# A change to a kernel

A Trainium2 kernel in raw Bass. Each change is traced through the code before it is run; then its result is given, and at the end why.

## The inputs

From the reference program:

~~~python
D_MODEL = 1024
BATCH = 1
SEQ = 256
DEPTH = 1
D_MIX = D_MODEL
HEAD_DIM = 64
SB_HEADS = 8
SB_WIDTH = SB_HEADS * HEAD_DIM
SG_HEADS = 8
SG_WIDTH = SG_HEADS * HEAD_DIM
D_IN = 3 * SB_WIDTH + 2 * SG_WIDTH
CHUNK = 128
Q_BLOCK = 128
N_GROUPS = 4
EXPERTS_PER_GROUP = 8
TOP_K = 2
D_EXPERT = 512
EPS = 1e-6
D_CONV = D_MODEL
CONV_A_WIDTH = 31
D_RNN = 1536
N_RNN_HEADS = 16
RNN_HEAD_DIM = D_RNN // N_RNN_HEADS
CONV_B_WIDTH = 4
LRU_C = 8.0
D_FF = 4 * D_MODEL
SPLITS = (D_CONV, D_CONV, D_RNN, D_RNN, D_MODEL, D_MODEL)
D_IN_2 = sum(SPLITS)
_drawn_inputs = setup_inputs
def setup_inputs(seed=0):
    out = dict(first_inputs(seed))
    for name, value in second_inputs(seed + 1).items():
        if name != "x":
            out[name + "_2"] = value
    return out
def setup_inputs(seed=0):
    import zlib
    import numpy as np
    out = dict(_drawn_inputs(seed))
    spreads = {}
    factors = {'sg_norm_g': 16.353,
     'b_spatial': 3.195,
     'sb_out_norm_g': 3.114,
     'sg_out_norm_g': 4.006,
     'b_router_group': 16.848,
     'b_router_expert': 22.877,
     'g_mix_2': 4.595,
     'conv_a_b_2': 14.82,
     'ln_g_2': 57.09,
     'ln_b_2': 54.663,
     'b_rg_a_2': 28.069,
     'b_rg_x_2': 51.592,
     'g_mlp_2': 10.375,
     'g_final_2': 23.217,
     'ffn_norm_g': 4.118,
     'b_in_2': 3.745,
     'conv_b_b_2': 3.859}
    for name, (base, spread) in spreads.items():
        noise = np.random.default_rng([zlib.crc32(name.encode()), seed]).standard_normal(out[name].shape)
        drawn = base * np.exp(spread * noise) if base else spread * noise
        out[name] = __import__('jax').numpy.asarray(drawn.astype(out[name].dtype))
    for name, factor in factors.items():
        out[name] = (out[name] * factor).astype(out[name].dtype)
    return out
~~~

## The kernel

This version passes the check below. Parts that the changes do not touch are left out, as marked.

~~~python
from contextlib import ExitStack
import numpy as np
import concourse.bass as bass
from concourse import mybir
F32 = mybir.dt.float32
F32R = mybir.dt.float32r
I32 = mybir.dt.int32
ALU = mybir.AluOpType
ACT = mybir.ActivationFunctionType
AX_X = mybir.AxisListType.X
P = 128
T = 256
TT = T // P
D = 1024
KC = D // P
# ... lines 16 to 19 left out
EXPERTS = GROUPS * EXPERTS_PER_GROUP
D_EXPERT = 512
SLOTS = 32
EVEN, ODD = (1, 2, 3), (4, 5, 0)
STRIPS = P // SLOTS
PACK = 4
PACKS = EXPERTS // PACK
# ... lines 27 to 32 stand in the diff
IN1_BLOCKS = 5
IN1_ORDER = [3, 4, 2, 0, 1]
IN1_HALVES, IN1_HI = 2 * IN1_BLOCKS, 3
VUG_HALVES = 6
# ... lines 37 to 64 left out
B_COMB, B_GATE, B_DOWN, B_TURN, B_GATHER = 0, 2, 4, 6, 7
V_BIN, V_CAB, V_LNG, V_LNB, V_CBB, V_BRA, V_BRX, V_LAM = 0, 56, 64, 72, 80, 92, 104, 116
def build(nc, A, out):
    ctx = ExitStack()
    with ctx:
        def sb(name, shape, dt=F32):
            return ctx.enter_context(nc.sbuf_tensor(name, shape, dt))
        def sem(name):
            return ctx.enter_context(nc.semaphore(name))
# ... lines 74 to 76 left out
        slot = [mem[:, s * SLOT_FLOATS:(s + 1) * SLOT_FLOATS] for s in range(RING)]
# ... lines 78 to 92 left out
        X = sb("X", [P, TT, D])
        HN = sb("HN", [P, TT, KC, P])
        hn_at = nc.sbuf_base - 4 * TT * D
        HT = sb("HT", [P, KC, T])
        ht_at = nc.sbuf_base - 4 * TT * D
        ident = sb("ident", [P, P])
# ... lines 99 to 103 left out
        before = masks[:, 3, :]
        upto = masks[:, 4, :]
        maskbias = masks[:, 5, :]
        eps = sb("eps", [P, 1])
        iota_i = sb("iota_i", [P, SLOTS], I32)
        iota_s = sb("iota_s", [P, SLOTS])
        gains = sb("gains", [P, 5, KC])
        G_ATTN, G_MIX, G_FFN, G_MIX2, G_MLP2 = range(5)
        VEC = sb("VEC", [P, P])
# ... lines 113 to 118 left out
        ss = sb("ss", [P, 16])
        rstd = sb("rstd", [P, 16])
        sp8 = sb("sp8", [P, 4, RC])
        extra_row = sb("extra_row", [1, 5, 16])
        extra_i = sb("extra_i", [1, 5, 16], I32)
        order_i = sb("order_i", [1, EXPERTS + 1], I32)
        first_rank = sb("first_rank", [P, 16])
        rank_iota = sb("rank_iota", [P, SLOTS])
        PS = ctx.enter_context(nc.psum_tensor("PS", [P, 8, 512], F32))
# ... lines 128 to 139 left out
        HG = mem[:, a0 + D:a0 + 3 * D].rearrange("p (a d) -> p a d", a=TT)
        third_at = aend - 3 * SLOT_FLOATS
# ... lines 142 to 145 left out
        routed, combine, rank = c(TT, EXPERTS), c(TT, EXPERTS), c(TT, EXPERTS)
        sel, selw = c(TT, P), c(TT, P)
        XG = c(KC, P)
        CT = c(T)
# ... lines 150 to 155 stand in the diff
        UP = c(KC, PAD + T)
# ... lines 157 to 210 left out
        loaded = [sem(f"loaded{s}") for s in range(RING)]
# ... lines 212 to 218 stand in the diff
        split_norms = ("attn", "mix", "mix2", "mlp2")
# ... lines 220 to 226 left out
        consts = sem("consts")
# ... lines 228 to 235 stand in the diff
        tables_turned, tables_ready = sem("tables_turned"), sem("tables_ready")
# ... lines 237 to 245 left out
        extra_ready = sem("extra_ready")
        sel_ready, gath_ps, xg_ready = sem("sel_ready"), sem("gath_ps"), sem("xg_ready")
        ct_ps, ct_ready = sem("ct_ps"), sem("ct_ready")
# ... lines 249 to 257 stand in the diff
        z_ps, z_bank_free = sem("z_ps"), sem("z_bank_free")
# ... lines 259 to 295 left out
        L_A, L_O, L_F = 4, 6, 8
        late += [wa_d[:, :, BLOCK * n:BLOCK * (n + 1)] for n in range(2)]
        late += [wo_d[:, :, BLOCK * n:BLOCK * (n + 1)] for n in range(2)]
        for half in range(2):
            late += [w1_d[:, :, BLOCK * n:BLOCK * (n + 1)] for n in range(4 * half, 4 * half + 4)]
            late += [w2_d[:, 4 * n:4 * n + 4, :] for n in range(4 * half, 4 * half + 4)]
        LATE_UNITS, LATE_DVE = 12, 0
        U_A, U_O = 4, 8
# ... lines 304 to 337 left out
        def _(sp):
# ... lines 339 to 375 left out
            def load_expert(w, places, signals):
                for d, to, signal in zip((wg_d, wu_d), places, signals):
                    sp.dma_start(to, d[bass.ds(w, 1)].rearrange("e p n -> p (e n)")).then_inc(signal, 16)
            def load_down(w, place, signal):
                sp.dma_start(place.rearrange("p (k n) -> p k n", n=D), wd_d[bass.ds(w, 1)].rearrange("e p k n -> p (e k) n")).then_inc(signal, 16)
            first, second = ([(slot[s], loaded[s]) for s in slots] for slots in (EVEN, ODD))
            third = [(mem[:, third_at + n * SLOT_FLOATS:third_at + (n + 1) * SLOT_FLOATS], third_loaded) for n in range(3)]
            def load_gate_up(w, where):
                load_expert(w, [p for p, _ in where[0:2]], [q for _, q in where[0:2]])
            sp.wait_ge(*in1_used(3))
            sp.wait_ge(*in1_used(5))
# ... lines 387 to 393 stand in the diff
            sp.wait_ge(out1_ps, 4)
            load_gate_up(0, second)
            sp.wait_ge(out1_ps, 8)
            load_down(0, *second[2])
            sp.wait_ge(gu_done, 1)
            load_gate_up(3, second)
# ... lines 400 to 406 stand in the diff
                    load_gate_up(w, where)
                    sp.wait_ge(down_done, 2 * pair + (i - 1))
                    load_down(w, *where[2])
            def load_z(n):
                if n >= RAW:
                    sp.wait_ge(z_ps, 2 * (n - RAW + 1))
# ... lines 413 to 439 stand in the diff
                if n < 2:
# ... lines 441 to 445 left out
                rows_, width = src.shape[1], src.shape[2]
# ... lines 447 to 455 left out
            def link(ins):
                done[0] += 1
                ins.then_inc(pool_chain, 1)
                pool.wait_ge(pool_chain, done[0])
# ... lines 460 to 529 left out
        def _(act):
            done = [0]
            def link(ins):
                done[0] += 1
                ins.then_inc(act_chain, 1)
                act.wait_ge(act_chain, done[0])
            act.dma_start(gains[:, G_ATTN, :], vec(A["attn_norm_g"][0])).then_inc(gain_loaded, 16)
            def add_squares(rows_, col, scratch):
# ... lines 538 to 544 stand in the diff
                rms(name, col, TT, D)
            def split_hT(name):
                for n in range(4):
                    tt, ks = n // 2, slice(4 * (n % 2), 4 * (n % 2) + 4)
                    act.wait_ge(hT_ready, hT_count(name, n))
                    nc.scalar.activation(HT_hi[:, tt, ks, :], HT[:, ks, tt * P:(tt + 1) * P], ACT.Copy).then_inc(hT_hi_ready, 1)
# ... lines 551 to 628 left out
            def turn_combine(pack):
                act.wait_ge(ct_ps, pack + 1)
                act.wait_ge(comb_ps, 4 * pack + 1)
                nc.scalar.activation(CT, PS[:, B_GATHER, 0:T], ACT.Copy).then_inc(ct_ready, 1)
            def gate(e, i):
                act.wait_ge(gu_done, e + 1)
                nc.scalar.activation(silu[:, i % 2, :], PS[:, B_GATE + i % 2, 0:P], ACT.Silu).then_inc(silu_ready, 1)
            def hidden_turned(e, i):
                act.wait_ge(hidT_ps, e + 1)
                nc.scalar.activation(hidT[:, i % 2, :], PS[:, B_TURN, 0:P], ACT.Copy).then_inc(hidT_ready, 1)
            def collect(e, i):
                act.wait_ge(down_done, e + 1)
                for j in range(2):
# ... lines 642 to 648 stand in the diff
                gate(e + 1, 1)
                for i in range(PACK):
# ... lines 651 to 654 left out
            def split_half(n):
                act.wait_ge(raw_loaded[n % RAW], 16 * (n // RAW + 1))
# ... lines 657 to 677 stand in the diff
            for tt in range(TT):
                act.wait_ge(gained, tt + 1)
                ins = nc.scalar.activation(square, HG[:, tt, :], ACT.Square, accum_out=ss[:, 12 + tt:13 + tt])
                if tt == 0:
# ... lines 682 to 688 stand in the diff
            def take_z(n):
# ... lines 690 to 816 left out
        def _(dve):
            done = [0]
            def link(ins):
                done[0] += 1
# ... lines 821 to 827 stand in the diff
            def plain(v):
                return v.rearrange("p (q k) -> p q k", k=KC)
            def normalise(name, col):
# ... lines 831 to 837 stand in the diff
                if name == "mix":
# ... lines 839 to 841 left out
                for n in range(4):
                    tt, half = n // 2, n % 2
                    dve.wait_ge(turned, 4 * norms.index(name) + n + 1)
# ... lines 845 to 922 left out
            inverse_rms("mix", 4, 2 * TT)
# ... lines 924 to 930 stand in the diff
            lam = VEC[:, V_LAM:V_LAM + RC]
# ... lines 932 to 996 left out
            def select(first, e0, n_experts, w):
                rk, cb = rank[:, :, e0], combine[:, :, e0]
                for tt in range(TT):
                    one = sel[:, tt, 0:n_experts * SLOTS].rearrange("p (e s) -> p e s", e=n_experts)
                    two = selw[:, tt, 0:n_experts * SLOTS].rearrange("p (e s) -> p e s", e=n_experts)
                    link(nc.vector.tensor_tensor(one, rk[:, tt].unsqueeze(2).broadcast_to((P, n_experts, SLOTS)),
                                                 first.unsqueeze(1).broadcast_to((P, n_experts, SLOTS)), ALU.is_equal))
# ... lines 1004 to 1015 stand in the diff
                dve.wait_ge(silu_ready, e + 1)
                nc.vector.tensor_tensor(hid[:, i % 2, :], silu[:, i % 2, :], PS[:, B_GATE + i % 2, P:2 * P], ALU.mult).then_inc(hid_ready, 1)
            def collect(e, i):
                dve.wait_ge(down_done, e + 1)
                for j in range(2, 4):
                    ins = nc.vector.tensor_copy(Y[SLOTS * i:SLOTS * (i + 1), D_STRIP * j:D_STRIP * (j + 1)],
                                                PS[SLOTS * j:SLOTS * (j + 1), B_DOWN + i % 2, 0:D_STRIP])
                ins.then_inc(y_dve, 1)
            def add_pack(pack):
                for n in range(4):
                    half, tt = slice((n // 2) * BLOCK, (n // 2 + 1) * BLOCK), n % 2
                    dve.wait_ge(comb_ps, 4 * pack + (n + 2))
                    nc.vector.tensor_tensor(X[:, tt, half], X[:, tt, half], PS[:, B_COMB + n % 2, :], ALU.add).then_inc(comb_free, 1)
            def select_loop(base, first, e0, n_experts):
                rk, cb = rank[:, :, e0], combine[:, :, e0]
                for tt in range(TT):
                    one = sel[:, tt, 0:n_experts * SLOTS].rearrange("p (e s) -> p e s", e=n_experts)
                    nc.vector.tensor_tensor(one, rk[:, tt].unsqueeze(2).broadcast_to((P, n_experts, SLOTS)),
                                            first.unsqueeze(1).broadcast_to((P, n_experts, SLOTS)), ALU.is_equal).then_inc(sel_made, 1)
                dve.wait_ge(sel_made, base + TT)
                for tt in range(TT):
                    one = sel[:, tt, 0:n_experts * SLOTS].rearrange("p (e s) -> p e s", e=n_experts)
                    two = selw[:, tt, 0:n_experts * SLOTS].rearrange("p (e s) -> p e s", e=n_experts)
                    ins = nc.vector.tensor_tensor(two, one, cb[:, tt].unsqueeze(2).broadcast_to((P, n_experts, SLOTS)), ALU.mult)
                ins.then_inc(sel_ready, 1)
            def plan_extra_tiles():
                dve.wait_ge(count_ps, 1)
                link(nc.vector.tensor_copy(extra_f[:, 0, :], PS[0:1, B_COMB, 0:EXPERTS]))
                place_row, over_row, last_row, order_row = iota_s[0:1, :], extra_f[:, 4, :], extra_f[:, 5, 0:1], extra_f[:, 6, :]
# ... lines 1045 to 1076 stand in the diff
                link(nc.vector.memset(extra_f[:, 2, :], 1.0))
                link(nc.vector.tensor_tensor_scan(extra_f[:, 3, :], extra_f[:, 2, :], extra_f[:, 1, :], 0.0, ALU.mult, ALU.add))
# ... lines 1079 to 1086 left out
                link(nc.vector.tensor_reduce(extra_row[:, 2, :], extra_cmp[:, :, :], AX_X, ALU.max))
# ... lines 1088 to 1100 stand in the diff
                dve.wait_ge(first_ready, 1)
            def expert_pack(pack):
# ... lines 1103 to 1106 left out
                dve.wait_ge(gath_ps, 2 * pack + 2)
# ... lines 1108 to 1120 left out
            expert_pack(0)
# ... lines 1122 to 1161 stand in the diff
            inverse_rms("first", 10, TT)
# ... lines 1163 to 1165 left out
            nc.vector.tensor_tensor(ss[:, 12:14], ss[:, 12:14], r1, ALU.mult).then_inc(mix2_in, 1)
# ... lines 1167 to 1173 stand in the diff
            dve.sem_inc(z_bank_free, Z_BANKS)
# ... lines 1175 to 1331 left out
            for n in range(4):
                dve.wait_ge(w2_used, MLP_W2)
                half = slice((n % 2) * BLOCK, (n % 2 + 1) * BLOCK)
                nc.vector.tensor_copy(X[:, n // 2, half], PS[:, 2 * (n % 2) + n // 2, :]).then_inc(x4_ready, 1)
            inverse_rms("last", 0, TT)
            for tt in range(TT):
                nc.vector.scalar_tensor_tensor(fin[:, tt, :], X[:, tt, :], rstd[:, tt:tt + 1], g_last[:, :], ALU.mult, ALU.mult).then_inc(fin_ready, 1)
        @block.tensor
        def _(pe):
            def turn_rows(name):
# ... lines 1342 to 1348 stand in the diff
            def three_passes(dst, terms, start, stop):
# ... lines 1350 to 1464 left out
            def gather(pack):
                pe.wait_ge(sel_ready, pack + 1)
                pe.wait_ge(ct_ready, pack)
                for r in range(2):
# ... lines 1469 to 1473 left out
                    ins.then_inc(gath_ps, 1)
                pe.wait_ge(xg_ready, 2 * pack + 2)
# ... lines 1476 to 1501 stand in the diff
                pe.wait_ge(ct_ready, pack + 1)
                for n in range(4):
                    half, tt = n // 2, n % 2
                    pe.wait_ge(comb_free, 4 * pack + (n + 1))
                    nc.tensor.matmul(PS[:, B_COMB + n % 2, :], CT[:, tt * P:(tt + 1) * P], Y[:, half * BLOCK:(half + 1) * BLOCK],
                                     start=True, stop=True).then_inc(comb_ps, 1)
            def place(pack, i, part):
                if isinstance(pack, int) and pack == 0 and i < 3:
                    if i == 2:
                        return third_at + part * SLOT_FLOATS, (third_loaded, 16 * 3)
# ... lines 1512 to 1529 stand in the diff
                    nc.tensor.matmul(PS[:, n, :], ident[:, :], X[:, tt, half * BLOCK:(half + 1) * BLOCK], start=True, stop=False,
                                     skip_group_check=True)
            gather(0)
            pe.sem_inc(comb_ps, 1)
# ... lines 1534 to 1544 left out
            def first_ranks():
                pe.wait_ge(extra_ready, 1)
                nc.tensor.matmul(PS[:, B_COMB + 1, 0:16], ones[0:1, :], extra_row[0:1, 2, :], start=True, stop=True).then_inc(first_ps, 1)
                pe.wait_ge(first_ready, 1)
            expert_pack(0)
            with pe.Fori(1, PACKS - 1) as pack:
# ... lines 1551 to 1595 stand in the diff
                for h in range(IN2_GROUP):
# ... lines 1597 to 1712 left out
~~~

## The check

Each version is built for the chip and then run in the instruction-level simulator with its race detector on. The run must end, and the outputs must be finite and agree with the reference within bounds. A version can fail by a data race, a semaphore race, a deadlock, NaN or inf, wrong values, a read of memory that it has not written, or a refusal by the build. The simulator fills memory that was never written with NaN and refuses most reads of bytes that still belong to an earlier tile.

## Change 1, to the kernel above

~~~diff
--- before.py
+++ after.py
@@ -27,6 +27,7 @@
 F_STRIP = D_EXPERT // STRIPS
 D_STRIP = D // STRIPS
 EXTRA_MAX = 2 * T // SLOTS - 1
+OVER_AT = EXPERTS - PACK
 BLOCK = 512
 SLOT_FLOATS = KC * BLOCK
 RING = 6
@@ -150,6 +151,10 @@
         silu, hid, hidT = c(2, P), c(2, P), c(2, P)
         extra_f, extra_cmp = c(8, EXPERTS)[0:1], c(16, EXPERTS)[0:1]
         swap = c(4, TT, 1)
+        spare = HT[:, :, :].rearrange("p k t -> p (k t)")
+        over_Y, over_CT = spare[0:SLOTS, 0:D], spare[0:SLOTS, D:D + T]
+        over_X = spare[:, D + T:D + 2 * T].rearrange("p (k s) -> p k s", k=KC)
+        over_silu, over_hid, over_hidT = (spare[:, D + 2 * T + n * P:D + 2 * T + (n + 1) * P] for n in range(3))
         b2_at = 4 * SLOT_FLOATS
         c = carver(b2_at, aend)
         Z = c(ZC - KC, T)
@@ -212,7 +217,7 @@
         third_loaded = sem("third_loaded")
         gained, gained_squares, mix2_in = sem("gained"), sem("gained_squares"), sem("mix2_in")
         swapped = sem("swapped")
-        extra_loaded = [sem(f"extra_loaded{s}") for s in range(3)]
+        over_loaded = sem("over_loaded")
         raw_loaded = [sem(f"raw_loaded{s}") for s in range(RAW)]
         late_loaded = [sem(f"late_loaded{s}") for s in range(4)]
         z_hi_ready, z_rest_ready = sem("z_hi_ready"), sem("z_rest_ready")
@@ -228,8 +233,8 @@
         pool_chain, dve_chain, act_chain = sem("pool_chain"), sem("dve_chain"), sem("act_chain")
         qz_ready = sem("qz_ready")
         norms = ["attn", "mix", "ffn", "mix2", "mlp2"]
-        rms_ready = {n: sem(f"rms_ready_{n}") for n in norms + ["vg", "first", "last"]}
-        rows = {n: sem(f"rows_{n}") for n in norms}
+        rms_ready, rms_order = sem("rms_ready"), ("attn", "vg", "mix", "ffn", "first", "mix2", "mlp2", "last")
+        rows, rows_before = sem("rows"), {"attn": 0, "mix": TT, "ffn": 3 * TT, "mix2": 4 * TT, "mlp2": 5 * TT}
         turned = sem("turned")
         hT_ready = sem("hT_ready")
         wsp_turned, wspT_ready = sem("wsp_turned"), sem("wspT_ready")
@@ -249,9 +254,14 @@
         gu_done, silu_ready, hid_ready = sem("gu_done"), sem("silu_ready"), sem("hid_ready")
         hidT_ps, hidT_ready, down_done = sem("hidT_ps"), sem("hidT_ready"), sem("down_done")
         y_act, y_dve, comb_ps = sem("y_act"), sem("y_dve"), sem("comb_ps")
+        over_picked, over_sel, over_gath = sem("over_picked"), sem("over_sel"), sem("over_gath")
+        over_x_ready, over_ct = sem("over_x_ready"), sem("over_ct")
+        over_gu, over_gated, over_hid_ready = sem("over_gu"), sem("over_gated"), sem("over_hid_ready")
+        over_turned, over_hidT_ready, over_down_done = sem("over_turned"), sem("over_hidT_ready"), sem("over_down_done")
+        over_y, over_comb, over_added, over_finished = sem("over_y"), sem("over_comb"), sem("over_added"), sem("over_finished")
         moe_done, comb_free = sem("moe_done"), sem("comb_free")
         x2_ready = sem("x2_ready")
-        sel_made, first_ps, first_ready, slot_ranks = sem("sel_made"), sem("first_ps"), sem("first_ready"), sem("slot_ranks")
+        sel_made, first_ps, first_ready = sem("sel_made"), sem("first_ps"), sem("first_ready")
         tap_step, short_step = [sem(f"tap_step{i}") for i in range(2)], [sem(f"short_step{i}") for i in range(2)]
         w2_used = sem("w2_used")
         lru_square, lru_root, var_in, var_root = sem("lru_square"), sem("lru_root"), sem("var_in"), sem("var_root")
@@ -387,7 +397,7 @@
             load_gate_up(1, first)
             sp.wait_ge(*in1_used(7))
             load_down(1, *first[2])
-            sp.wait_ge(rows["mix"], 2 * TT)
+            sp.wait_ge(rows, rows_before["ffn"])
             sp.wait_ge(tables_turned, 1)
             load_gate_up(2, third)
             load_down(2, *third[2])
@@ -400,7 +410,7 @@
             sp.wait_ge(down_done, 1)
             load_down(3, *second[2])
             sp.wait_ge(extra_ready, 1)
-            with sp.Fori(2, EXPERTS // 2) as pair:
+            with sp.Fori(2, OVER_AT // 2) as pair:
                 for i, where in enumerate((first, second)):
                     w = sp.value_load(order_i[0:1, bass.ds(2 * pair + i, 1)], min_val=0, max_val=EXPERTS - 1)
                     sp.wait_ge(gu_done, 2 * pair + (i - 1))
@@ -413,27 +423,48 @@
                 h = IN2_ORDER[n]
                 sp.dma_start(z_raw(n).rearrange("p (k n) -> p k n", n=HALF),
                              w_in2[:, :, h * HALF:(h + 1) * HALF]).then_inc(raw_loaded[n % RAW], 16)
+            def placed(p):
+                return sp.value_load(order_i[0:1, p:p + 1], min_val=0, max_val=EXPERTS - 1)
+            w = placed(OVER_AT)
+            load_gate_up(w, third)
+            load_down(w, *third[2])
+            w = placed(OVER_AT + 1)
+            sp.wait_ge(gu_done, OVER_AT)
+            load_gate_up(w, second)
+            sp.wait_ge(down_done, OVER_AT)
+            load_down(w, *second[2])
+            w = placed(OVER_AT + 2)
+            load_gate_up(w, first)
+            load_down(w, *first[2])
+            def over_expert(j):
+                e = sp.value_load(extra_i[0:1, 1, bass.ds(j, 1)], min_val=0, max_val=EXPERTS - 1)
+                return sp.value_load(order_i[0:1, bass.ds(e, 1)], min_val=0, max_val=EXPERTS - 1)
+            def load_over(w):
+                load_expert(w, [p for p, _ in third[0:2]], [over_loaded, over_loaded])
+                load_down(w, third[2][0], over_loaded)
+            n_extra = sp.value_load(extra_i[0:1, 0, 0:1], min_val=0, max_val=EXTRA_MAX)
+            with sp.If(n_extra > 0):
+                w = over_expert(0)
+                again = sp.value_load(extra_i[0:1, 2, 0:1], min_val=0, max_val=1)
+                with sp.If(again < 1):
+                    sp.sem_inc(over_loaded, 3 * 16)
+                with sp.If(again > 0):
+                    sp.wait_ge(down_done, OVER_AT + 1)
+                    load_over(w)
+            w = placed(OVER_AT + 3)
+            sp.wait_ge(gu_done, OVER_AT + 2)
+            load_gate_up(w, second)
+            sp.wait_ge(down_done, OVER_AT + 2)
+            load_down(w, *second[2])
             sp.wait_ge(down_done, EXPERTS - 1)
             for n in range(RAW):
                 load_z(n)
-            def extra_weights(j):
-                e = sp.value_load(extra_i[0:1, 1, bass.ds(j, 1)], min_val=0, max_val=EXPERTS - 1)
-                w = sp.value_load(order_i[0:1, bass.ds(e, 1)], min_val=0, max_val=EXPERTS - 1)
-                again = sp.value_load(extra_i[0:1, 4, bass.ds(j, 1)], min_val=0, max_val=1)
-                with sp.If(again < 1):
-                    for part in range(3):
-                        sp.sem_inc(extra_loaded[part], 16)
-                with sp.If(again > 0):
-                    sp.wait_ge(down_done, j + EXPERTS)
-                    load_expert(w, [slot[s] for s in ODD[0:2]], extra_loaded[0:2])
-                    load_down(w, slot[ODD[2]], extra_loaded[2])
-            n_extra = sp.value_load(extra_i[0:1, 0, 0:1], min_val=0, max_val=EXTRA_MAX)
-            with sp.If(n_extra > 0):
-                extra_weights(0)
             with sp.If(n_extra > 1):
                 with sp.Fori(1, EXTRA_MAX) as j:
                     with sp.If(j < n_extra):
-                        extra_weights(j)
+                        w = over_expert(j)
+                        sp.wait_ge(over_down_done, j)
+                        load_over(w)
             for n in range(RAW, IN2_HALVES):
                 load_z(n)
             for n, src in enumerate(late):
@@ -538,7 +569,7 @@
                 link(nc.scalar.activation(scratch, rows_, ACT.Square, accum_out=ss[:, col:col + 1]))
             def rms(name, col, n, width):
                 nc.scalar.activation(rstd[:, col:col + n], ss[:, col:col + n], ACT.Sqrt, scale=1.0 / width,
-                                     bias=eps[:, :]).then_inc(rms_ready[name], 1)
+                                     bias=eps[:, :]).then_inc(rms_ready, 1)
             def row_squares(name, col):
                 for tt in range(TT):
                     add_squares(X[:, tt, :], col + tt, square)
@@ -642,7 +673,7 @@
                     ins = nc.scalar.activation(Y[SLOTS * i:SLOTS * (i + 1), D_STRIP * j:D_STRIP * (j + 1)],
                                                PS[SLOTS * j:SLOTS * (j + 1), B_DOWN + i % 2, 0:D_STRIP], ACT.Copy)
                 ins.then_inc(y_act, 1)
-            with act.Fori(0, PACKS) as pack:
+            with act.Fori(0, PACKS - 1) as pack:
                 e = PACK * pack
                 turn_combine(pack)
                 gate(e, 0)
@@ -657,21 +688,34 @@
                 if n >= HI:
                     act.wait_ge(z_ps, 2 * (n - HI + 1))
                 nc.scalar.activation(z_hi(n), z_raw(n), ACT.Copy).then_inc(z_hi_ready, 1)
+            def over_tile(j):
+                act.wait_ge(over_gath, j + 1)
+                nc.scalar.activation(over_CT, PS[0:SLOTS, B_GATHER, T:2 * T], ACT.Copy).then_inc(over_ct, 1)
+                act.wait_ge(over_gu, j + 1)
+                nc.scalar.activation(over_silu, PS[:, B_GATHER, 0:P], ACT.Silu).then_inc(over_gated, 1)
+                act.wait_ge(over_turned, j + 1)
+                nc.scalar.activation(over_hidT, PS[:, B_TURN, 0:P], ACT.Copy).then_inc(over_hidT_ready, 1)
+                act.wait_ge(over_down_done, j + 1)
+                for n in range(2):
+                    ins = nc.scalar.activation(over_Y[:, D_STRIP * n:D_STRIP * (n + 1)],
+                                               PS[SLOTS * n:SLOTS * (n + 1), B_GATHER, 0:D_STRIP], ACT.Copy)
+                ins.then_inc(over_y, 1)
+            act.wait_ge(extra_ready, 1)
+            n_extra = act.value_load(extra_i[0:1, 0, 0:1], min_val=0, max_val=EXTRA_MAX)
+            turn_combine(PACKS - 1)
+            for i in range(PACK):
+                gate(OVER_AT + i, i)
+                hidden_turned(OVER_AT + i, i)
+                collect(OVER_AT + i, i)
+                if i == 0:
+                    with act.If(n_extra > 0):
+                        over_tile(0)
             split_half(0)
             split_half(1)
-            def extra_tile(j):
-                turn_combine(j + PACKS)
-                gate(j + EXPERTS, 0)
-                hidden_turned(j + EXPERTS, 0)
-                collect(j + EXPERTS, 0)
-            act.wait_ge(extra_ready, 1)
-            n_extra = act.value_load(extra_i[0:1, 0, 0:1], min_val=0, max_val=EXTRA_MAX)
-            with act.If(n_extra > 0):
-                extra_tile(0)
             with act.If(n_extra > 1):
                 with act.Fori(1, EXTRA_MAX) as j:
                     with act.If(j < n_extra):
-                        extra_tile(j)
+                        over_tile(j)
             act.preload_act_table_set(SQRT_SET)
             act.wait_ge(moe_done, 1)
             row_squares("first", 10)
@@ -682,7 +726,7 @@
                     link(ins)
             ins.then_inc(gained_squares, 1)
             act.wait_ge(mix2_in, 1)
-            nc.scalar.activation(rstd[:, 12:14], ss[:, 12:14], ACT.Sqrt, scale=1.0 / D, bias=eps[:, :]).then_inc(rms_ready["mix2"], 1)
+            nc.scalar.activation(rstd[:, 12:14], ss[:, 12:14], ACT.Sqrt, scale=1.0 / D, bias=eps[:, :]).then_inc(rms_ready, 1)
             split_half(2)
             split_hT("mix2")
             split_half(3)
@@ -821,7 +865,7 @@
                 ins.then_inc(dve_chain, 1)
                 dve.wait_ge(dve_chain, done[0])
             def inverse_rms(name, col, n):
-                dve.wait_ge(rms_ready[name], 1)
+                dve.wait_ge(rms_ready, rms_order.index(name) + 1)
                 link(nc.vector.reciprocal(rstd[:, col:col + n], rstd[:, col:col + n]))
             def permuted(tt):
                 return HN[:, tt, :, :].rearrange("p k q -> p q k")
@@ -831,7 +875,7 @@
                 inverse_rms(name, col, TT)
                 for tt in range(TT):
                     nc.vector.tensor_scalar(permuted(tt), plain(X[:, tt, :]), rstd[:, col + tt:col + tt + 1], None,
-                                            ALU.mult).then_inc(rows[name], 1)
+                                            ALU.mult).then_inc(rows, 1)
             def apply_gain(name, g, free=None, credits=0):
                 if name == "attn":
                     dve.wait_ge(gain_loaded, 16)
@@ -924,7 +968,7 @@
             for tt in range(TT):
                 for half_n, src in enumerate((ao, so)):
                     nc.vector.tensor_scalar(permuted(tt)[:, 64 * half_n:64 * half_n + 64, :], plain(src[:, tt, :]),
-                                            rstd[:, 4 + 2 * half_n + tt:5 + 2 * half_n + tt], None, ALU.mult).then_inc(rows["mix"], 1)
+                                            rstd[:, 4 + 2 * half_n + tt:5 + 2 * half_n + tt], None, ALU.mult).then_inc(rows, 1)
             apply_gain("mix", G_MIX)
             rest_hT("mix")
             dve.wait_ge(tables_ready, 3)
@@ -1004,12 +1048,12 @@
                     ins = nc.vector.tensor_tensor(two, one, cb[:, tt].unsqueeze(2).broadcast_to((P, n_experts, SLOTS)), ALU.mult)
                 return ins
             select(iota_s[:, :], slice(0, PACK), PACK, None).then_inc(sel_ready, 1)
-            def take_gathered(pack, slots=P):
+            def take_gathered(pack):
                 for r in range(2):
                     dve.wait_ge(gath_ps, 2 * pack + (r + 1))
                     ks = slice(4 * r, 4 * r + 4)
-                    nc.vector.tensor_tensor(XG[:, ks, 0:slots], PS[:, B_GATHER, :].rearrange("p (k s) -> p k s", k=4)[:, :, 0:slots],
-                                            gains[:, G_FFN, ks].unsqueeze(2).broadcast_to((P, 4, slots)), ALU.mult).then_inc(xg_ready, 1)
+                    nc.vector.tensor_tensor(XG[:, ks, :], PS[:, B_GATHER, :].rearrange("p (k s) -> p k s", k=4),
+                                            gains[:, G_FFN, ks].unsqueeze(2).broadcast_to((P, 4, P)), ALU.mult).then_inc(xg_ready, 1)
             take_gathered(0)
             dve.sem_inc(comb_free, 2)
             def hidden(e, i):
@@ -1045,32 +1089,31 @@
                 link(nc.vector.tensor_scalar(over_row, extra_f[:, 0, :], float(SLOTS), None, ALU.is_gt))
                 link(nc.vector.tensor_tensor(over_row, over_row, place_row, ALU.mult))
                 link(nc.vector.tensor_reduce(last_row, over_row, AX_X, ALU.max))
-                spare = extra_f[:, 5, 1:2]
-                link(nc.vector.tensor_scalar(spare, last_row, float(PACK), float(EXPERTS), ALU.is_lt, ALU.mult))
-                link(nc.vector.tensor_tensor(last_row, last_row, spare, ALU.add))
-                link(nc.vector.tensor_scalar(last_row, last_row, float(EXPERTS - 1), None, ALU.min))
+                stay = extra_f[:, 5, 1:2]
+                link(nc.vector.tensor_scalar(stay, last_row, float(PACK), float(OVER_AT), ALU.is_lt, ALU.mult))
+                link(nc.vector.tensor_tensor(last_row, last_row, stay, ALU.max))
                 hot_row, to_last = extra_f[:, 7, :], over_row
                 link(nc.vector.tensor_scalar(hot_row, place_row, last_row, None, ALU.is_equal))
-                link(nc.vector.tensor_scalar(to_last, place_row, -1.0, float(EXPERTS - 1), ALU.mult, ALU.add))
+                link(nc.vector.tensor_scalar(to_last, place_row, -1.0, float(OVER_AT), ALU.mult, ALU.add))
                 link(nc.vector.tensor_tensor(to_last, to_last, hot_row, ALU.mult))
                 link(nc.vector.tensor_tensor(order_row, place_row, to_last, ALU.add))
-                link(nc.vector.tensor_copy(order_row[:, EXPERTS - 1:EXPERTS], last_row))
+                link(nc.vector.tensor_copy(order_row[:, OVER_AT:OVER_AT + 1], last_row))
                 nc.vector.tensor_copy(order_i[:, 0:EXPERTS], order_row)
                 link(nc.vector.tensor_copy(order_i[:, EXPERTS:EXPERTS + 1], last_row))
                 e_last = dve.value_load(order_i[0:1, EXPERTS:EXPERTS + 1], min_val=PACK, max_val=EXPERTS - 1)
                 for n, v in enumerate((rank, combine)):
                     nc.vector.tensor_copy(swap[:, 2 * n], v[:, :, bass.ds(e_last, 1)])
-                    nc.vector.tensor_copy(swap[:, 2 * n + 1], v[:, :, EXPERTS - 1:EXPERTS])
+                    nc.vector.tensor_copy(swap[:, 2 * n + 1], v[:, :, OVER_AT:OVER_AT + 1])
                 nc.vector.tensor_copy(extra_f[:, 5, 2:3], extra_f[:, 0, bass.ds(e_last, 1)])
-                nc.vector.tensor_copy(extra_f[:, 5, 3:4], extra_f[:, 0, EXPERTS - 1:EXPERTS]).then_inc(swapped, 1)
+                nc.vector.tensor_copy(extra_f[:, 5, 3:4], extra_f[:, 0, OVER_AT:OVER_AT + 1]).then_inc(swapped, 1)
                 dve.wait_ge(swapped, 1)
                 for n, v in enumerate((rank, combine)):
                     nc.vector.tensor_copy(v[:, :, bass.ds(e_last, 1)], swap[:, 2 * n + 1]).then_inc(swapped, 1)
                 nc.vector.tensor_copy(extra_f[:, 0, bass.ds(e_last, 1)], extra_f[:, 5, 3:4]).then_inc(swapped, 1)
                 dve.wait_ge(swapped, 4)
                 for n, v in enumerate((rank, combine)):
-                    nc.vector.tensor_copy(v[:, :, EXPERTS - 1:EXPERTS], swap[:, 2 * n])
-                link(nc.vector.tensor_copy(extra_f[:, 0, EXPERTS - 1:EXPERTS], extra_f[:, 5, 2:3]))
+                    nc.vector.tensor_copy(v[:, :, OVER_AT:OVER_AT + 1], swap[:, 2 * n])
+                link(nc.vector.tensor_copy(extra_f[:, 0, OVER_AT:OVER_AT + 1], extra_f[:, 5, 2:3]))
                 link(nc.vector.tensor_scalar(extra_f[:, 1, :], extra_f[:, 0, :], float(SLOTS), None, ALU.is_gt))
                 for k in range(2, T // SLOTS):
                     link(nc.vector.scalar_tensor_tensor(extra_f[:, 1, :], extra_f[:, 0, :], float(SLOTS * k), extra_f[:, 1, :], ALU.is_gt, ALU.add))
@@ -1088,13 +1131,10 @@
                 link(nc.vector.tensor_tensor(extra_row[:, 2, :], tiles, extra_row[:, 2, :], ALU.subtract))
                 link(nc.vector.tensor_scalar(extra_row[:, 2, :], extra_row[:, 2, :], 1.0, float(SLOTS), ALU.add, ALU.mult))
                 link(nc.vector.tensor_scalar(extra_row[:, 0, :], tiles, 0.0, sums[:, EXPERTS - 1:EXPERTS], ALU.mult, ALU.add))
-                is_third, is_last = extra_f[:, 2, 0:16], extra_f[:, 2, 16:32]
-                link(nc.vector.tensor_scalar(is_third, extra_row[:, 1, :], 2.0, None, ALU.is_equal))
-                link(nc.vector.tensor_scalar(is_last, extra_row[:, 1, :], float(EXPERTS - 1), None, ALU.is_equal))
-                link(nc.vector.tensor_copy(extra_row[:, 3, :], is_third))
-                link(nc.vector.tensor_tensor(is_last, is_last, is_third, ALU.add))
-                link(nc.vector.tensor_scalar(extra_row[:, 4, :], is_last, -1.0, 1.0, ALU.mult, ALU.add))
-                nc.vector.tensor_copy(extra_i[:, :, :], extra_row[:, :, :]).then_inc(extra_ready, 1)
+                elsewhere = extra_f[:, 2, 0:16]
+                link(nc.vector.tensor_scalar(elsewhere, extra_row[:, 1, :], float(OVER_AT), None, ALU.not_equal))
+                nc.vector.tensor_copy(extra_i[:, 2, :], elsewhere)
+                nc.vector.tensor_copy(extra_i[:, 0:2, :], extra_row[:, 0:2, :]).then_inc(extra_ready, 1)
             def take_first_ranks():
                 dve.wait_ge(first_ps, 1)
                 nc.vector.tensor_copy(first_rank[:, :], PS[:, B_COMB + 1, 0:16]).then_inc(first_ready, 1)
@@ -1122,40 +1162,58 @@
             with dve.Fori(1, PACKS - 1) as pack:
                 expert_pack(pack)
             n_extra = dve.value_load(extra_i[0:1, 0, 0:1], min_val=0, max_val=EXTRA_MAX)
-            def extra_select(j):
+            def over_select(j):
                 e = dve.value_load(extra_i[0:1, 1, bass.ds(j, 1)], min_val=0, max_val=EXPERTS - 1)
-                dve.wait_ge(gath_ps, 2 * j + 2 * PACKS)
-                dve.wait_ge(ct_ps, j + PACKS)
-                nc.vector.tensor_scalar(rank_iota[:, :], iota_s[:, :], first_rank[:, bass.ds(j, 1)], None, ALU.add).then_inc(slot_ranks, 1)
-                dve.wait_ge(slot_ranks, j + 1)
-                select_loop(TT * j + TT * (PACKS - 1), rank_iota[:, :], bass.ds(e, 1), 1)
-            def extra_outputs(j):
-                hidden(j + EXPERTS, 0)
-                collect(j + EXPERTS, 0)
-                add_pack(j + PACKS)
-            dve.wait_ge(gath_ps, 2 * PACKS)
-            dve.wait_ge(ct_ps, PACKS)
-            link(nc.vector.memset(sel, 0.0))
-            link(nc.vector.memset(selw, 0.0))
+                if isinstance(j, int):
+                    dve.wait_ge(gath_ps, 2 * PACKS)
+                    dve.wait_ge(ct_ps, PACKS)
+                else:
+                    dve.wait_ge(over_gath, j)
+                nc.vector.tensor_scalar(rank_iota[:, :], iota_s[:, :], first_rank[:, bass.ds(j, 1)], None, ALU.add).then_inc(over_picked, 1)
+                dve.wait_ge(over_picked, 2 * j + 1)
+                one, two = sel[:, :, 0:SLOTS], selw[:, :, 0:SLOTS]
+                nc.vector.tensor_tensor(one, rank[:, :, bass.ds(e, 1)].broadcast_to((P, TT, SLOTS)),
+                                        rank_iota[:, :].unsqueeze(1).broadcast_to((P, TT, SLOTS)), ALU.is_equal).then_inc(over_picked, 1)
+                dve.wait_ge(over_picked, 2 * j + 2)
+                nc.vector.tensor_tensor(two, one, combine[:, :, bass.ds(e, 1)].broadcast_to((P, TT, SLOTS)),
+                                        ALU.mult).then_inc(over_sel, 1)
+            def over_hidden(j):
+                dve.wait_ge(over_gath, j + 1)
+                nc.vector.tensor_tensor(over_X, PS[:, B_GATHER, 0:KC * SLOTS].rearrange("p (k s) -> p k s", k=KC),
+                                        gains[:, G_FFN, :].unsqueeze(2).broadcast_to((P, KC, SLOTS)), ALU.mult).then_inc(over_x_ready, 1)
+                dve.wait_ge(over_gated, j + 1)
+                nc.vector.tensor_tensor(over_hid, over_silu, PS[:, B_GATHER, P:2 * P], ALU.mult).then_inc(over_hid_ready, 1)
+            def over_outputs(j):
+                dve.wait_ge(over_down_done, j + 1)
+                for n in range(2, 4):
+                    ins = nc.vector.tensor_copy(over_Y[:, D_STRIP * n:D_STRIP * (n + 1)],
+                                                PS[SLOTS * n:SLOTS * (n + 1), B_GATHER, 0:D_STRIP])
+                ins.then_inc(over_y, 1)
+                for n in range(4):
+                    half, tt = slice((n // 2) * BLOCK, (n // 2 + 1) * BLOCK), n % 2
+                    dve.wait_ge(over_comb, 4 * j + (n + 1))
+                    nc.vector.tensor_tensor(X[:, tt, half], X[:, tt, half], PS[:, B_COMB + n % 2, :], ALU.add).then_inc(over_added, 1)
+                dve.wait_ge(over_added, 4 * j + 4)
+                dve.sem_inc(over_finished, 1)
+            with dve.If(n_extra > 0):
+                over_select(0)
             for i in range(PACK):
-                hidden(EXPERTS - PACK + i, i)
-                if i == 2:
-                    with dve.If(n_extra > 0):
-                        take_gathered(PACKS, SLOTS)
-                collect(EXPERTS - PACK + i, i)
+                hidden(OVER_AT + i, i)
                 if i == 1:
                     with dve.If(n_extra > 0):
-                        extra_select(0)
+                        over_outputs(0)
+                collect(OVER_AT + i, i)
+                if i == 0:
+                    with dve.If(n_extra > 0):
+                        over_hidden(0)
             add_pack(PACKS - 1)
-            with dve.If(n_extra > 0):
-                extra_outputs(0)
+            dve.wait_ge(comb_free, 4 * PACKS + 2)
             with dve.If(n_extra > 1):
                 with dve.Fori(1, EXTRA_MAX) as j:
                     with dve.If(j < n_extra):
-                        extra_select(j)
-                        take_gathered(j + PACKS, SLOTS)
-                        extra_outputs(j)
-            dve.wait_ge(comb_free, 4 * n_extra + (4 * PACKS + 2))
+                        over_select(j)
+                        over_hidden(j)
+                        over_outputs(j)
             dve.sem_inc(moe_done, 1)
             for tt in range(TT):
                 nc.vector.tensor_tensor(HG[:, tt, :], X[:, tt, :], g_first[:, :], ALU.mult).then_inc(gained, 1)
@@ -1167,7 +1225,7 @@
             inverse_rms("mix2", 12, TT)
             link(nc.vector.tensor_tensor(r2, r2, r1, ALU.mult))
             for tt in range(TT):
-                nc.vector.tensor_scalar(permuted(tt), plain(HG[:, tt, :]), rstd[:, 12 + tt:13 + tt], None, ALU.mult).then_inc(rows["mix2"], 1)
+                nc.vector.tensor_scalar(permuted(tt), plain(HG[:, tt, :]), rstd[:, 12 + tt:13 + tt], None, ALU.mult).then_inc(rows, 1)
             for tt in range(TT):
                 nc.vector.tensor_scalar(X[:, tt, :], HG[:, tt, :], rstd[:, 10 + tt:11 + tt], None, ALU.mult).then_inc(x2_ready, 1)
             apply_gain("mix2", G_MIX2)
@@ -1342,7 +1400,7 @@
                 for n in range(4):
                     tt, half = n // 2, n % 2
                     if n % 2 == 0:
-                        pe.wait_ge(rows[name], (tt + 1) * (2 if name == "mix" else 1))
+                        pe.wait_ge(rows, rows_before[name] + (tt + 1) * (2 if name == "mix" else 1))
                     for k in range(4):
                         ins = nc.tensor.transpose(PS[:, 4 + n, k * P:(k + 1) * P], HN[:, tt, 4 * half + k, :], ident[:, :])
                     ins.then_inc(turned, 1)
@@ -1476,26 +1534,25 @@
                 for tt in range(TT):
                     ins = nc.tensor.transpose(PS[:, B_GATHER, tt * P:(tt + 1) * P], selw[:, tt, :], ident[:, :])
                 ins.then_inc(ct_ps, 1)
-            def gate_up(at, i):
+            def gate_up(at, bank, xg, done):
                 w = mem[:, at:at + 2 * SLOT_FLOATS].rearrange("p (w k n) -> p w k n", w=2, k=KC)
                 for k in range(KC):
                     for j in range(STRIPS):
-                        ins = nc.tensor.matmul(PS[SLOTS * j:SLOTS * (j + 1), B_GATE + i % 2, 0:2 * F_STRIP].rearrange("p (w n) -> p w n", w=2),
-                                               XG[:, k, SLOTS * i:SLOTS * (i + 1)], w[:, :, k, F_STRIP * j:F_STRIP * (j + 1)],
+                        ins = nc.tensor.matmul(PS[SLOTS * j:SLOTS * (j + 1), bank, 0:2 * F_STRIP].rearrange("p (w n) -> p w n", w=2),
+                                               xg[:, k, :], w[:, :, k, F_STRIP * j:F_STRIP * (j + 1)],
                                                start=k == 0, stop=k == KC - 1, tile_position=(0, SLOTS * j))
-                ins.then_inc(gu_done, 1)
+                ins.then_inc(done, 1)
             def turn_hidden(e, i):
                 pe.wait_ge(hid_ready, e + 1)
                 nc.tensor.transpose(PS[:, B_TURN, 0:P], hid[:, i % 2, :], ident[:, :]).then_inc(hidT_ps, 1)
-            def down(e, at, i):
-                pe.wait_ge(hidT_ready, e + 1)
+            def down(at, bank, hT, done):
                 w = mem[:, at:at + SLOT_FLOATS].rearrange("p (k n) -> p k n", n=D)
                 for k in range(STRIPS):
                     for j in range(STRIPS):
-                        ins = nc.tensor.matmul(PS[SLOTS * j:SLOTS * (j + 1), B_DOWN + i % 2, 0:D_STRIP],
-                                               hidT[:, i % 2, SLOTS * k:SLOTS * (k + 1)], w[:, k, D_STRIP * j:D_STRIP * (j + 1)],
+                        ins = nc.tensor.matmul(PS[SLOTS * j:SLOTS * (j + 1), bank, 0:D_STRIP],
+                                               hT[:, SLOTS * k:SLOTS * (k + 1)], w[:, k, D_STRIP * j:D_STRIP * (j + 1)],
                                                start=k == 0, stop=k == STRIPS - 1, tile_position=(0, SLOTS * j))
-                ins.then_inc(down_done, 1)
+                ins.then_inc(done, 1)
             def combine_pack(pack, y_count):
                 pe.wait_ge(y_act, y_count)
                 pe.wait_ge(y_dve, y_count)
@@ -1512,18 +1569,23 @@
                     s = (ODD, EVEN)[i][part]
                     return s * SLOT_FLOATS, (loaded[s], 32 + 16 * (s == 0))
                 s = (EVEN, ODD)[i % 2][part]
+                if isinstance(pack, int) and pack == PACKS - 1 and i % 2 == 0:
+                    if i == 0:
+                        return third_at + part * SLOT_FLOATS, (third_loaded, 16 * 6)
+                    return s * SLOT_FLOATS, (loaded[s], 32 * pack + 16)
                 return s * SLOT_FLOATS, (loaded[s], 32 * pack + 16 * ((i + 1) // 2 + 1 + (s == 0)))
             def expert_gate_up(pack, i):
                 if i == 0:
                     pe.wait_ge(xg_ready, 2 * pack + 2)
                 for part in range(2):
                     pe.wait_ge(*place(pack, i, part)[1])
-                gate_up(place(pack, i, 0)[0], i)
+                gate_up(place(pack, i, 0)[0], B_GATE + i % 2, XG[:, :, SLOTS * i:SLOTS * (i + 1)], gu_done)
             def expert_down(pack, i):
                 turn_hidden(PACK * pack + i, i)
                 at, come = place(pack, i, 2)
                 pe.wait_ge(*come)
-                down(PACK * pack + i, at, i)
+                pe.wait_ge(hidT_ready, PACK * pack + (i + 1))
+                down(at, B_DOWN + i % 2, hidT[:, i % 2, :], down_done)
             def residual_first():
                 for n in range(4):
                     half, tt = n // 2, n % 2
@@ -1551,45 +1613,60 @@
                 expert_pack(pack)
             pe.wait_ge(extra_ready, 1)
             n_extra = pe.value_load(extra_i[0:1, 0, 0:1], min_val=0, max_val=EXTRA_MAX)
-            def in_third(j):
-                return pe.value_load(extra_i[0:1, 3, bass.ds(j, 1)], min_val=0, max_val=1)
-            def extra_gate_up(j):
-                third = in_third(j)
-                for part in range(2):
-                    pe.wait_ge(extra_loaded[part], 16 * j + 16)
-                pe.wait_ge(xg_ready, 2 * j + (2 * PACKS + 2))
-                with pe.If(third > 0):
-                    gate_up(third_at, 0)
-                with pe.If(third < 1):
-                    gate_up(ODD[0] * SLOT_FLOATS, 0)
-            def extra_down(j):
-                third = in_third(j)
-                turn_hidden(j + EXPERTS, 0)
-                pe.wait_ge(extra_loaded[2], 16 * j + 16)
-                with pe.If(third > 0):
-                    down(j + EXPERTS, third_at + 2 * SLOT_FLOATS, 0)
-                with pe.If(third < 1):
-                    down(j + EXPERTS, ODD[2] * SLOT_FLOATS, 0)
-                combine_pack(j + PACKS, j + (EXPERTS + 1))
+            def over_gate_up(j):
+                pe.wait_ge(over_sel, j + 1)
+                if isinstance(j, int):
+                    pe.wait_ge(xg_ready, 2 * PACKS)
+                    pe.wait_ge(ct_ready, PACKS)
+                else:
+                    pe.wait_ge(over_y, 2 * j)
+                for k in range(KC):
+                    for tt in range(TT):
+                        ins = nc.tensor.matmul(PS[:, B_GATHER, k * SLOTS:(k + 1) * SLOTS], HN[:, tt, k, :], sel[:, tt, 0:SLOTS],
+                                               start=tt == 0, stop=tt == TT - 1)
+                for tt in range(TT):
+                    ins = nc.tensor.transpose(PS[0:SLOTS, B_GATHER, T + tt * P:T + (tt + 1) * P], selw[:, tt, 0:SLOTS], ident[:, :])
+                ins.then_inc(over_gath, 1)
+                pe.wait_ge(over_loaded, 3 * 16 * j + 3 * 16)
+                pe.wait_ge(over_x_ready, j + 1)
+                pe.wait_ge(over_ct, j + 1)
+                gate_up(third_at, B_GATHER, over_X, over_gu)
+            def over_down(j):
+                pe.wait_ge(over_hid_ready, j + 1)
+                nc.tensor.transpose(PS[:, B_TURN, 0:P], over_hid, ident[:, :]).then_inc(over_turned, 1)
+                pe.wait_ge(over_hidT_ready, j + 1)
+                down(third_at + 2 * SLOT_FLOATS, B_GATHER, over_hidT, over_down_done)
+            def over_combine(j):
+                pe.wait_ge(over_y, 2 * j + 2)
+                pe.wait_ge(comb_free, 4 * (PACKS - 1 if isinstance(j, int) else PACKS) + 2)
+                for n in range(4):
+                    half, tt = n // 2, n % 2
+                    if n >= 2 or not isinstance(j, int):
+                        pe.wait_ge(over_added, 4 * j + (n - 1))
+                    nc.tensor.matmul(PS[:, B_COMB + n % 2, :], over_CT[:, tt * P:(tt + 1) * P], over_Y[:, half * BLOCK:(half + 1) * BLOCK],
+                                     start=True, stop=True).then_inc(over_comb, 1)
+                if isinstance(j, int):
+                    pe.wait_ge(over_finished, 1)
             expert_gate_up(PACKS - 1, 0)
-            for i in range(PACK):
-                if i == 2:
-                    with pe.If(n_extra > 0):
-                        gather(PACKS)
-                if i + 1 < PACK:
-                    expert_gate_up(PACKS - 1, i + 1)
+            expert_down(PACKS - 1, 0)
+            with pe.If(n_extra > 0):
+                over_gate_up(0)
+            expert_gate_up(PACKS - 1, 1)
+            with pe.If(n_extra > 0):
+                over_down(0)
+            expert_down(PACKS - 1, 1)
+            with pe.If(n_extra > 0):
+                over_combine(0)
+            for i in range(2, PACK):
+                expert_gate_up(PACKS - 1, i)
                 expert_down(PACKS - 1, i)
-            with pe.If(n_extra > 0):
-                extra_gate_up(0)
             combine_pack(PACKS - 1, EXPERTS)
-            with pe.If(n_extra > 0):
-                extra_down(0)
             with pe.If(n_extra > 1):
                 with pe.Fori(1, EXTRA_MAX) as j:
                     with pe.If(j < n_extra):
-                        gather(j + PACKS)
-                        extra_gate_up(j)
-                        extra_down(j)
+                        over_gate_up(j)
+                        over_down(j)
+                        over_combine(j)
             turn_rows("mix2")
             pe.wait_ge(hT_rest_ready, split_count("mix2", 3))
             def z_round(r, after_lru):
~~~

### Trace

1. Hunks in order.
- `OVER_AT = EXPERTS - PACK` = 28 (EXPERTS = 4·8 = 32, PACKS = 8).
- `spare` views HT (2048 floats) as over_Y, over_CT, over_X, over_silu, over_hid, over_hidT.
- Semaphores: three `extra_loaded` become `over_loaded`; `rms_ready` and `rows` become one each; `slot_ranks` goes; fifteen `over_*` are added.
- SP: the pair loop ends at 14; experts 28 to 31 go to third, second, first, second; overflow weights go to third.
- ACT: the last pack is unrolled, with `over_tile`.
- DVE: the swap targets column 28; extra_i rows 0 to 2 are used; `over_select/hidden/outputs` are new.
- PE: `gate_up` and `down` take bank and operands; `place` changes for pack 7; over tiles use banks 7, 6, 0 and 1.

2. HT carving. over_Y is 0:1024, over_CT 1024:1280, over_X 1280:1536 (8·32 = 256), and the three 128-wide tiles are 1536:1920. All fit in 2048 and are disjoint. Old HT readers on PE precede `over_gath` in its queue, and DVE and ACT wait on `over_gath` before their first over_X or over_CT write. Other uses of `ht_at` are in left-out lines.

3. Merged semaphores. `rms_ready` is incremented by ACT only, and ScalarE is strict FIFO by the Trainium skill's TensorE page. The waits are index+1 in `rms_order`. `rows` gets attn 2, mix 2·2 = 4, ffn 2, mix2 2, mlp2 2, giving bases 0, 2, 6, 8, 10, exactly `rows_before`. SP's `rows_before["ffn"]` = 6 is the end of mix. Closed by the counts. Semaphore total: fourteen names go (7 rms, 4 rows, 2 extra_loaded, slot_ranks) and fifteen come, net plus one; the total is not visible.

4. Weight slots. The last pair is 13 (experts 26, 27). Expert 28 overwrites third, last used by expert 2, and `down_done` ≥ 26 has been awaited. Expert 29 takes ODD after `gu_done` 28 and `down_done` 28, so 27 is finished. Expert 30 takes EVEN, whose holder 26 is covered. Expert 31 waits for 30 on both, so 29 is finished.
PE counts: EVEN has the IN1 load at 16, expert 1 at 32, expert 4 at 48, expert 26 at 32·6+32 = 224, so expert 30 is at 240 = `32 * pack + 16`. ODD keeps 256 for 29 and 272 for 31 (slot 0 plus 16). Third has six DMAs, 96. All match.

5. Order planning. `stay` is 28 if last < 4, and the max leaves last otherwise. `to_last` gives order[last] = 28 and order[28] = last. Every overloaded place is then ≤ 28, so if tile 0 is place 28 its weights stay in third; `elsewhere` is 0 and SP adds 48. Otherwise SP waits `down_done` 29 and reloads 48 worth. Does the reload beat expert 28's read? No: 29 means expert 28's down completed. extra_i rows 0 and 1 and row 2 are written before `extra_ready` fires on the later instruction of the same FIFO queue. Rows 3 and 4 have no readers left. Is row 2 needed for j ≥ 1? No, the loop always reloads.

6. Tile 0, dependency walk. DVE `over_select(0)` waits `gath_ps` 16 and `ct_ps` 8, so sel and selw are free; `over_picked` goes 1, 2, and `over_sel` 1. PE waits `xg_ready` 16 and `ct_ready` 8, so bank 7 has been read. ACT `turn_combine(7)` waits `comb_ps` 29 = 1+4·7, met by pack 6.
PE: over_gate_up, gate_up 29, over_down, down 29, over_combine. ACT: collect 28, over_tile, gate 29. DVE: collect 28, over_hidden, hidden 29, over_outputs, collect 29. over_down needs `over_hid_ready`, from DVE before hidden 29. down 29 needs `silu_ready` 30, from ACT after over_tile, which needs only `over_down_done` 1. over_combine needs `over_y` 2, given by ACT and by DVE's over_outputs before its first `over_comb` wait. No cycle.

7. Banks. Bank 6: expert 28's copy is proved by `hidT_ready` 29, and the overflow copy by `over_hidT_ready` before turn_hidden 29. Bank 7 is rewritten by gate_up after `over_x_ready` and `over_ct`, and by down after `over_hid_ready` (itself after `over_gated`). Banks 0 and 1: `comb_free` 4·7+2 = 30 clears pack 6; n = 2, 3 wait `over_added` 1, 2; `over_finished` 1 precedes combine_pack(7).

8. Is bank 7 read by two engines at once? ACT waits `over_gath` j+1 and reads `PS[0:SLOTS, B_GATHER, T:2 * T]`. DVE waits the same value and reads `PS[:, B_GATHER, 0:KC * SLOTS]`. Nothing orders the pair, and both touch bank 7, quadrant 0. The Trainium skill's PSUM page says such a pair collides on the chip, reads against reads included. The columns are disjoint and neither access writes, so no byte is raced. Whether the simulator's detector reports a read pair is not shown. This one stays open. The Y copies use quadrants 0, 1 on ACT and 2, 3 on DVE, and over_silu is ordered before over_hid, so no second pair exists.

9. Later tiles. For j = 1: DVE waits `over_gath` 1 and selects with `over_picked` 3, 4. PE waits `over_sel` 2 and `over_y` 2, so bank 7 is read out. SP waits `over_down_done` 1 before reloading third; PE waits `over_loaded` 96. Combine waits `comb_free` 34, then `over_added` 3, 4, 5, 6 for n = 0 to 3. For j = 14 (the loop's last): `over_loaded` 720, `over_added` 55 first; the same pattern. over_CT is rewritten after `over_gath` 2, which follows PE's previous combine. over_y cannot mix tiles, since PE holds tile j+1 until both halves of j arrive.

10. X adds. Tile 0's adds follow `over_comb`, itself after `comb_free` 30, so pack 6's adds are complete. Pack 7's adds follow `over_added` 4. Loop adds follow the moved wait `comb_free` 34. mix2's writes to HT come after `over_added` has proved the PE reads complete.

11. Operands. over_CT and over_Y both start at partition 0 with K = 32. The transposes of selw[:, tt, 0:32] write 32 partitions by 128. gate_up's `xg[:, k, :]` is [128, 32] in both uses, and over_hidT slices are [128, 32]. Broadcast of [P, TT, 1] to [P, TT, 32] is well formed. The removed memsets of sel served a 128-slot gather; now only columns 0:32 are read, all freshly written.

12. Weighing. Slots, counts, swap and order all close. The riskiest new access is the concurrent pair on bank 7; for data it is closed by `pe.wait_ge(over_x_ready, j + 1)` and `pe.wait_ge(over_ct, j + 1)` before the next write, while a bank-conflict report (B) remains the main danger if the detector counts two reads. HT's unseen aliases and the semaphore total are smaller risks. The forecast is a pass, with limited confidence.

Verdict before the run: it passes the check (chance of passing: 60 in 100).

### Result

The version failed with a data race.

~~~text
PsumBankConflict: PSUM bank conflict (core 0): Activation READ(PS) and the earlier DVE READ(PS) both use PSUM bank 7, partitions 0-31, and nothing orders them: the earlier instruction is DVE instruction #338 and engine Activation is only synchronized with DVE instructions through #335.
Prior Instruction I-1955 : DVE TensorTensor wait:S[over_gath]>=1 out=[dt.float32@HT_set+1280:[[2048, 128], [1, 256]]] in=[dt.float32@PS_set+3584:[[4096, 128], [1, 256]], dt.float32@gains_set+16:[[40, 128], [1, 8], [0, 32]]] op=AluOpType.mult  update:S[over_x_ready]++1
Current Instruction I-857 : ACT Activation wait:S[over_gath]>=1 out=[dt.float32@HT_set+1024:[[2048, 32], [1, 256]]] in=[dt.float32@PS_set+3840:[[4096, 32], [1, 256]], 0, 1, 0] func=ActivationFunctionType.Copy  update:S[over_ct]++1
~~~

## Trying a fix

Step 8 of the trace already found this fault: the DVE TensorTensor (I-1955, `PS_set+3584`, `over_x_ready`) and the ACT Copy (I-857, `PS_set+3840`, `over_ct`) each wait only for `over_gath` 1. `over_tile` must also wait for `over_x_ready`; DVE needs nothing from ACT there.

~~~diff
--- before.py
+++ after.py
@@ -691,4 +691,5 @@
             def over_tile(j):
                 act.wait_ge(over_gath, j + 1)
+                act.wait_ge(over_x_ready, j + 1)
                 nc.scalar.activation(over_CT, PS[0:SLOTS, B_GATHER, T:2 * T], ACT.Copy).then_inc(over_ct, 1)
                 act.wait_ge(over_gu, j + 1)
~~~

The ACT copy now follows the DVE read for every `j`. The order adds no cycle: `over_hidden` sends `over_x_ready` before it waits for `over_gated`. The next increment comes only after PE has waited for `over_y`, so the new wait is not raced. The other bank 7 reads are in separate quadrants or ordered by `over_gated`. Left-out aliases of `ht_at` could still hide a second fault, so a pass is likely rather than sure. Chance of passing: 71 in 100.

The patched version passed the check.

The run confirms that one added wait clears the conflict and that nothing behind it fails the check; the patched version was not run on a chip. The patch cures the fault and keeps the change whole. It gives up the overlap of ACT's `over_CT` copy with DVE's read. The kept wait for `over_gath` is redundant, since `over_x_ready` implies it. The aliases of `ht_at` were only a guess at left-out lines.

## Why change 1 failed

The deciding rule stands in the Trainium skill's PSUM page: two engines may not use one bank and quadrant at once, reads against reads included, whatever the columns.

Before the change, `gather` made PE wait for `xg_ready` before it transposed into B_GATHER and raised `ct_ps`, so ACT's copy always followed DVE's read. The change raises one semaphore for both readers.

A chip would be harmed when the reads overlap: that page measured ScalarE-read with VectorE-read as raising `PSUM_COLLISION`, with status 1004 and mostly wrong data.

The trace in hindsight. Step 8 found the exact pair and the rule, then left it open because the detector's treatment of a read pair "is not shown". The page gives read against read as a hardware error, and nothing ordered the pair, so a failure was the better forecast. Step 12 ranked it as the main danger and still forecast a pass; the two waits it cited order only the next PE write, not the two reads.

Step 5 says that every overloaded place is at most 28 after the swap. That is false: only the last one moves to 28, so with places 29 and 31 overloaded, place 29 stays overloaded. It is harmless, since `elsewhere` compares only with `OVER_AT` and any other place has its weights loaded again, and it has no part in this fault.

Step 8's reasons for the Y copies and for over_silu and over_hid hold. Step 12's smaller risks, HT aliases and the semaphore total, did not stop the patched version.

To carry over. When a change lets two engines use one PSUM bank, for instance by releasing ACT and DVE with the same semaphore, check that one engine's access waits for the other's completion wherever they share a bank and quadrant, even if both only read and the columns are disjoint.
